# A change to a kernel

A Trainium2 kernel in raw Bass. Each change is traced through the code before it is run; then its result is given, and at the end why.

## The inputs

From the reference program:

~~~python
D_MODEL = 1024
BATCH = 1
SEQ = 256
DEPTH = 2
N_MIXERS = 2
ROPE_THETA = 500000.0
ROT_DIM = 16
Q_BLOCK = 128
NORM_EPS = 1e-6
NEG_INF = -1e30
DA_HEAD_DIM = 64
DA_V_DIM = 2 * DA_HEAD_DIM
DA_HEADS = D_MODEL // DA_V_DIM
NSA_HEAD_DIM = 64
NSA_HEADS = D_MODEL // NSA_HEAD_DIM
NSA_KV_GROUPS = 2
NSA_HEADS_PER_GROUP = NSA_HEADS // NSA_KV_GROUPS
NSA_CMP_BLOCK = 32
NSA_CMP_STRIDE = 16
NSA_CMP_HIDDEN = 4 * NSA_HEAD_DIM
NSA_SEL_BLOCK = 64
NSA_TOP_N = 16
NSA_WINDOW = 512
NSA_FORCE = 1e4
NSA_IN_DIM = NSA_HEADS * NSA_HEAD_DIM + 6 * NSA_KV_GROUPS * NSA_HEAD_DIM + 3 * NSA_HEADS
MOE_GROUPS = 4
MOE_EXPERTS_PER_GROUP = 8
MOE_EXPERTS = MOE_GROUPS * MOE_EXPERTS_PER_GROUP
MOE_TOP_K = 2
MOE_HIDDEN = D_MODEL // 4
N_MEM = 256
MLSTM_HEADS = 4
MLSTM_HEAD_DIM = D_MODEL // 16
MLSTM_WIDTH = MLSTM_HEADS * MLSTM_HEAD_DIM
MLSTM_CHUNK = 64
MLSTM_CONV = 4
CONF_CHANNELS = D_MODEL // 4
CONF_KERNEL = 31
FOX_HEADS = 8
FOX_HEAD_DIM = D_MODEL // 16
FOX_BLOCK = 128
def setup_inputs(seed=0):
    out = dict(first_inputs(seed))
    for name, value in second_inputs(seed + 1).items():
        if name != "x":
            out[name + "_2"] = value
    return out
def setup_inputs(seed=0):
    import zlib
    import numpy as np
    out = dict(_drawn_inputs(seed))
    spreads = {}
    factors = {'nsa_cmp_pos': 4.171,
     'nsa_cmp_b1': 8.0,
     'moe_b_group': 4.867,
     'moe_b_expert': 2.715,
     'mlstm_conv_b_2': 3.1,
     'mlstm_b_i_2': 64.0,
     'conf_ln_w_2': 3.873,
     'conf_ln_b_2': 2.941,
     'norm_xattn_w_2': 4.175,
     'norm_mem_w_2': 3.564,
     'norm_final_w_2': 8.416,
     'norm_ffn_w_2': 3.726}
    for name, (base, spread) in spreads.items():
        noise = np.random.default_rng([zlib.crc32(name.encode()), seed]).standard_normal(out[name].shape)
        drawn = base * np.exp(spread * noise) if base else spread * noise
        out[name] = __import__('jax').numpy.asarray(drawn.astype(out[name].dtype))
    for name, factor in factors.items():
        out[name] = (out[name] * factor).astype(out[name].dtype)
    return out
~~~

## The kernel

This version passes the check below. Parts that the changes do not touch are left out, as marked.

~~~python
import math
from contextlib import ExitStack
import numpy as np
import concourse.bass as bass
from concourse import mybir
P = 128
D = 1024
T = 256
KC = D // P
NTILE = 256
HID = 256
NEG = -1e30
# ... lines 13 to 29 left out
NFREE = 2048
SETS_ADA = 2 * 6 * D // NFREE
ADA_IN = {"a0": [(1, -2, 2), (1, -1, 4), (1, 0, 6), (1, 1, 8), (2, 3, 3), (2, 4, 6), (2, 5, 8)],
          "a1": [(4, j - 2, j + 1) for j in range(8)] + [(5, j + 8, j + 1) for j in range(8)]}
# ... lines 34 to 53 left out
CONSTS = [("ident", P), ("mean_d", P), ("invfreq", 1), ("eps", 1), ("halfpi", 1), ("mean_128", P), ("mean_64", P),
# ... lines 55 to 62 left out
NCONST = _at
# ... lines 64 to 119 left out
RUNS = [("ada0", "diff_q", "diff_k", "diff_v", "ada1", "ada2", "diff_o", "ada3"), "m0",
        ("nsa_kv", "nsa_q", "cmp", "ada4", "ada5", "nsa_o"), "m1",
        ("mix_in0", "x_v0", "x_k0", "mix_o0", "x_q0", "x_o0", "d0", "mix_in1", "x_v1", "x_k1", "mix_o1", "x_q1",
         "x_o1"), "m2"]
UNITS = {"m0": 9 * LEAD + 9, "m1": 9 * LEAD + 9, "m2": 3 * M2}
# ... lines 125 to 147 left out
def build(nc, t):
    ctx = ExitStack()
    with ctx:
# ... lines 151 to 153 left out
        def S(name):
            if name not in sems:
                sems[name] = ctx.enter_context(nc.semaphore(name))
            return sems[name]
        CON = sb("CON", [P, NCONST])
# ... lines 159 to 204 left out
        NTH = {"m0": 0, "m1": 1, "m2": 2}
        SETS = {"m0": E1, "m1": E1, "m2": E2}
# ... lines 207 to 243 left out
        PSB = [ctx.enter_context(nc.psum_tensor(f"B{i}", [P, 512], F32)) for i in range(8)]
# ... lines 245 to 249 left out
        ADA_COLS = [PSB[1] if i >= 4 else PSB[0] for i in range(SETS_ADA)]
        TAIL_BIG = [False, True, False, True, False, False]
        LNMEAN, LNVAR = PSB[7][:, T:2 * T], PSB[3][:, T:2 * T]
        def con(name, n=None, rows=P):
            a = CAT[name]
            return CON[0:rows, a:a + (n or dict(CONSTS)[name])]
        def col(name, i=0):
            return COLS[:, COL[name] + i:COL[name] + i + 1]
        ident = con("ident")
# ... lines 259 to 304 left out
        def out_bank(tag, p, u):
            pairs = ATTENDED[tag]
            if tag == "a1":
# ... lines 308 to 310 left out
        STAGES = [("a0", diff_pairs()), ("a1", nsa_pairs()), ("ml0", ml_pairs()), ("fx0", fox_pairs()), ("xt0", x_pairs()),
# ... lines 312 to 319 left out
        def score_banks(tag, p):
            return [PSB[0], PSB[3]] if tag == "a1" and p % 2 else [PSB[4], PSB[5]]
# ... lines 322 to 330 left out
        def mods(layer, part, c=None):
# ... lines 332 to 335 left out
        NORMS = {"n0": (X, H, AG[:, 0, :], mods(0, 0)), "m0": (X, H, AG[:, 1, :], mods(0, 3)),
                 "n1": (X, H, AG[:, 2, :], mods(1, 0)), "m1": (X, H, AG[:, 3, :], mods(1, 3)),
# ... lines 338 to 343 left out
        ORDER = ["n0", "m0", "n1", "m1", "f1", "x0", "mem", "xa0", "d0", "x1", "xa1", "m2", "y"]
        FILLED = ["n0", "m0", "n1", "m1", "f1", "x0", "mem", "mem0", "xa0", "d0", "x1", "mem1", "xa1", "m2", "y"]
# ... lines 346 to 349 left out
        BEFORE_NORM = {"diff_o": "m0", "nsa_o": "m1", "mix_o0": "xa0", "x_o0": "d0", "mix_o1": "xa1", "x_o1": "m2"}
# ... lines 351 to 355 left out
        ADA_ROWS = [PT[:, 0, :, :].rearrange("p a t -> p (a t)") if i == 0 else KVTF if i == 3 else SQF[:, 0:512]
                    for i in range(SETS_ADA)]
# ... lines 358 to 364 left out
        CYCLE = {"m0": [("mem", "pre", "low"), ("high", 0, 1), (2, 3, "sq"), (4, 5, 6), ("h", 7, 8), (9, 10, 11)],
                 "m1": [("mem", "pre", "low"), ("high", 0, 1), (2, 3, 4), (5, 6, 7), (8, 9, 10), (11, "sq", "h")]}
        NCYC = len(CYCLE["m0"])
# ... lines 368 to 390 left out
        def _(sp):
            for i in range(4):
                n = sum(k for _, k in ROW_TILES[i])
                sp.dma_start(SQ[0:n, i, 0:P], t[f"rows{i}"]).then_inc(S("rows_in"), 16)
            sp.dma_start(CON[:, 0:NFIRST], t["consts"][:, 0:NFIRST]).then_inc(S("con_in"), 16)
# ... lines 396 to 427 left out
            def wait_lent(tag, u):
# ... lines 429 to 432 left out
                elif u in ("low", "high"):
                    a = {"m0": "a0", "m1": "a1", "m2": "xt1"}[tag]
# ... lines 435 to 460 left out
            def load_triples(tag, src):
# ... lines 462 to 470 left out
                if tag == "m1":
# ... lines 472 to 477 left out
                sp.wait_ge(S("plan"), NTH[tag] + 1)
                final = sp.value_load(ITEMS[0:1, 1:2], min_val=1 + TAIL, max_val=W2 - 1)
                with sp.Fori(0, final) as before:
                    first = sp.value_load(FIRST[0:1, bass.ds(before + 1, 1)], min_val=0, max_val=3 * M2 * (E2 - 1))
                    for u, (c, part) in enumerate(order):
                        load_item(tag, before + 1, u, src[bass.ds(first + (3 * c + part), 1)].rearrange("a p n -> p (a n)"))
            def load_rest():
                sp.dma_start(CON[:, NFIRST:], t["consts"][:, NFIRST:]).then_inc(S("rest_in"), 16)
                sp.dma_start(SMW[:, :], t["small"]).then_inc(S("rest_in"), 16)
                sp.dma_start(RB[:, :, :].rearrange("p a b -> p (a b)"),
                             t["route_b"].to_broadcast([P, 108])).then_inc(S("rest_in"), 16)
                sp.dma_start(PB[:, :], t["pre_b"]).then_inc(S("rest_in"), 16)
                sp.dma_start(W2D[:, :, :, :].rearrange("p a b c -> p (a b c)"), t["cmp_w2"]).then_inc(S("rest_in"), 16)
            for run in RUNS:
                if run == "m2":
                    load_wide(run, t["wf3"])
                elif isinstance(run, str):
                    load_triples(run, t["wf0"] if run == "m0" else t["wf1"])
                else:
                    for name in run:
                        if name == "d0":
                            for c, part in chunk_order(M2):
                                load_unit("d0", (c, part), t["wf2"][3 * c + part])
                        elif name.startswith("ada"):
                            for k in range(KC):
                                load_unit(name, k, t["ada"][KC * int(name[3:]) + k])
                        else:
                            load_group(name)
                            if name == "diff_q":
                                load_rest()
            for r in range(4):
                sp.wait_ge(S("y_out"), r + 1)
                sp.dma_start(t["out"].rearrange("(s p) d -> p s d", p=P)[:, :, r * T:(r + 1) * T],
                             YTOK[:, :, r * T:(r + 1) * T]).then_inc(S("out_done"), 16)
            sp.wait_ge(S("out_done"), 64)
        @block.tensor
        def _(pe):
            def mm(out, lhsT, rhs, start, stop, **kw):
                return nc.tensor.matmul(out, lhsT, rhs, start=start, stop=stop, **kw)
            pe.wait_ge(S("con_in"), 16)
            pe.wait_ge(S("rows_in"), 64)
            for i in range(4):
                n = sum(k for _, k in ROW_TILES[i])
                last = nc.tensor.transpose(PSB[3][:, i * P:i * P + n], SQ[0:n, i, 0:P], ident[0:n, 0:n])
            last.then_inc(S("cols_mm"), 1)
            def turn_in(r):
                src = V if r < 4 else OTOK
                for c in range(2):
                    for s in range(2):
                        cc = 2 * (r % 4) + c
# ... lines 528 to 533 stand in the diff
                if k == 0 and i >= 1:
                    pe.wait_ge(S("ada_copied"), i)
                if k == 0 and i == 5:
                    pe.wait_ge(S("mods"), 5)
                for j in range(4):
                    last = mm(PSB[1][BLK * j:BLK * j + BLK, :], CACT[:, k, :], W[:, slot, 512 * j:512 * j + 512],
                              k == 0, k == KC - 1)
                last.then_inc(S("a_used"), 1)
            def ada_turn(i):
                pe.wait_ge(S("ada_copied"), i + 1)
                if i >= 1:
                    pe.wait_ge(S("mods"), i)
                for b in range(4):
                    last = nc.tensor.transpose(ADA_COLS[i][:, P * b:P * b + P], ADA_ROWS[i][:, P * b:P * b + P], ident)
                last.then_inc(S("ada_cols"), 1)
            def tile_in_two(name, i, src, ks, nk):
                (slot, use), q = USE[AT[name, i]], LIN0[name] + i
                w = W[:, slot, 0:nk * NTILE].rearrange("p (k n) -> p k n", k=nk)
                if ks[0] == 0:
                    pe.wait_ge(S(f"a_in{slot}"), 16 * use)
                    pe.wait_ge(S(f"lin_{OWNER[q - 2]}"), emptied(OWNER[q - 2], q - 2))
                for k in ks:
                    last = mm(PSB[q % 2][:, 0:T], w[:, k, 0:P], src[:, k, :], k == 0, k == nk - 1)
                if ks[-1] == nk - 1:
                    for k in range(nk):
                        last = mm(PSB[q % 2][:, T:2 * T], w[:, k, P:2 * P], src[:, k, :], k == 0, k == nk - 1)
                    last.then_inc(S("a_used"), 1)
            def tile(name, i, src, tokens=False, nk=KC, fresh=None, halfway=None):
                (slot, use), q = USE[AT[name, i]], LIN0[name] + i
                pe.wait_ge(S(f"a_in{slot}"), 16 * use)
                if q >= 2:
                    pe.wait_ge(S(f"lin_{OWNER[q - 2]}"), emptied(OWNER[q - 2], q - 2))
                w = W[:, slot, 0:nk * NTILE].rearrange("p (k n) -> p k n", k=nk)
                for s in range(2):
                    for k in range(nk):
                        if fresh == "heads" and s == 0:
                            pe.wait_ge(S("group_done"), k + 1)
                        elif fresh and s == 0:
                            pe.wait_ge(S("normed"), filled(fresh) - KC + k + 1)
                        o = PSB[q % 2][:, s * T:s * T + T]
                        if tokens:
                            last = mm(o, src[:, k, s * P:s * P + P], w[:, k, :], k == 0, k == nk - 1)
                        else:
                            last = mm(o, w[:, k, s * P:s * P + P], src[:, k, :], k == 0, k == nk - 1)
                    if halfway is not None and s == 0:
                        halfway()
                last.then_inc(S("a_used"), 1)
            def linear(name, src, tokens=False, nk=KC, fresh=None):
                after = BEFORE_NORM.get(name)
                for i in range(NTILES[name]):
# ... lines 584 to 611 left out
            def steps(tag):
                pairs = ATTENDED[tag]
                p0, o0 = BEFORE[tag]
                def scores(p):
                    x = pairs[p]
                    if tag == "a1":
# ... lines 618 to 621 left out
                    bank = score_banks(tag, p)
                    for qt in range(2):
                        kk = x["keys"][qt]
                        for u in range(2):
                            last = mm(bank[u][:, qt * T:qt * T + kk], x["q"][u][:, qt * P:qt * P + P],
                                      x["k"][u][:, 0:kk], True, x["kind"] != "fox")
                        if x["kind"] == "fox":
                            for u in range(2):
                                h = x["h"] + u
                                last = mm(bank[u][:, qt * T:qt * T + kk], con("sel", rows=8)[:, h * P:h * P + P],
                                          PRE[0:8, 9, 0:kk], False, True)
                    if x["kind"] == "ml":
                        for u in range(2):
                            h = x["h"] + u
                            last = mm(MLMASK[u], con("sel", rows=4)[:, h * P:h * P + P],
                                      PRE[0:4, 4, :], True, True)
                    last.then_inc(S("scores"), 1)
                def turn(p):
                    x, a = pairs[p], ATT[:, p % 3]
                    pe.wait_ge(S("weights"), p0 + p + 1)
                    if p:
                        pe.wait_ge(S("turned_out"), p0 + p)
                    for u in x["turns"]:
                        bank = [PSB[6], PSB[2]][u]
                        for kt, kr in enumerate(x["rows"]):
                            for qt in range(2):
                                if full(x, kt, qt):
                                    last = nc.tensor.transpose(bank[0:kr, kt * T + qt * P:kt * T + qt * P + P],
                                                               a[:, u, qt, kt * P:kt * P + kr], ident)
                    last.then_inc(S("turned"), 1)
                def mix(p):
                    x = pairs[p]
                    pe.wait_ge(S("turned_out"), p0 + p + 1)
                    if tag == "a0" and p >= 2:
                        pe.wait_ge(S("group_rms"), 2 * (p - 2) + 1)
                    before = (n_closed(pairs, p - 1) if p else 0) + max(1, len(x["outs"])) - 2
                    if tag == "a1":
                        before += 1
                    if x["first"] and before >= 1:
                        pe.wait_ge(S("outputs"), o0 + before)
                    for kt, kr in enumerate(x["rows"]):
                        q0 = 0 if full(x, kt, 0) else P
                        for u in x["turns"]:
                            last = mm(out_bank(tag, p, u)[x["parts"][u]:x["parts"][u] + x["dv"], q0:T],
                                      x["v"][u][kt], PT[0:kr, u, kt, q0:T], x["first"] and kt == 0,
                                      x["last"] and kt == len(x["rows"]) - 1)
                    last.then_inc(S("mixed"), 1)
                return scores, turn, mix
            def attend(tag):
                scores, turn, mix = steps(tag)
                n = len(ATTENDED[tag])
                scores(0)
                for i, k in ada_units(tag, -1):
                    ada_unit(i, k)
                scores(1)
                for p in range(n):
                    if p + 2 < n:
                        scores(p + 2)
                    for i, k in ada_units(tag, p):
# ... lines 681 to 696 stand in the diff
            def group_mean(tag, matrix, n):
                for r in range(n):
                    pe.wait_ge(S("group_sq"), GROUPED[tag] + r + 1)
                    if r >= 1:
                        pe.wait_ge(S("group_rms"), 2 * (GROUPED[tag] + r) - 1)
                    mm(PSB[3][:, :], con(matrix), SQ[:, 2 * r:2 * r + 2, :].rearrange("p c t -> p (c t)"),
                       True, True).then_inc(S("group_mean"), 1)
            def route(tag, small):
                pe.wait_ge(S("rest_in"), 80)
                a, w = SAT[small]
                for k in range(KC):
# ... lines 708 to 713 stand in the diff
                last.then_inc(S("rl"), 1)
            def ada_route(tag, point):
                if tag == "m0":
                    for k in range(*ADA_ROUTE[point]):
                        ada_unit(3, k)
            def tokens_and_counts(tag):
                sets = SETS[tag]
                for r in range(4):
                    for s in range(2):
                        for c in range(2):
                            last = nc.tensor.transpose(PSB[4 + r][:, s * T + c * P:s * T + c * P + P],
# ... lines 725 to 730 stand in the diff
                mm(PSB[3][:, sets:2 * sets], con("ones"), m0, True, False)
                mm(PSB[3][:, sets:2 * sets], con("tri"), m1, False, True)
                if tag != "m2":
                    mm(PSB[3][0:sets, 3 * sets:3 * sets + 2], m0, con("ones")[:, 0:2], True, False)
                    mm(PSB[3][0:sets, 3 * sets:3 * sets + 2], m1, con("ones")[:, 0:2], False, True)
# ... lines 736 to 741 stand in the diff
                def gather(w):
                    pe.wait_ge(S(f"pick_{tag}"), w + 1)
                    for b in range(2):
                        for k in range(4):
                            for s in range(2):
                                last = mm(PSB[2 + b][:, k * P:k * P + P],
                                          HTOK[:, s, (4 * b + k) * P:(4 * b + k) * P + P],
                                          PICK4[:, s, :, :].rearrange("p i n -> p (i n)"), s == 0, s == 1)
                    last.then_inc(S(f"gath_{tag}"), 1)
                def columns(w):
                    return [(BLK * j, BLK * j + BLK, min(j, 2) if isinstance(w, int) else 2 * (j // 2)) for j in range(4)]
                def gate_up(w, part):
                    units = units3(tag, w, part)
                    pe.wait_ge(*landed3(tag, w, part))
                    for k in range(4):
                        for a, b, j in columns(w):
                            last = mm(PSB[0][a:b, :], HG4[:, 4 * part + k, a:b], units[j][:, 512 * k:512 * k + 512],
                                      part == 0 and k == 0, part == 1 and k == 3)
                    last.then_inc(S(f"f_used_{tag}"), 3)
                def ranks():
                    pe.wait_ge(S("plan_dve"), 3 * NTH[tag] + 1)
                    mm(PSB[7][0:E1, 0:8], con("tri", rows=E1)[:, 0:E1], BS, True, True)
                    mm(PSB[7][0:E1, 8:16], con("ones", rows=E1)[:, 0:E1], BS, True, True).then_inc(S("plan_pe"), 1)
                def by_expert():
                    pe.wait_ge(S("plan_dve"), 3 * NTH[tag] + 2)
                    for i, src in enumerate((POS, CTOK)):
                        for s in range(2):
# ... lines 769 to 774 stand in the diff
                            mm(PSB[7][:, NENT * s:NENT * s + NENT], POSP[:, p, s * P:s * P + P], HOT[:, p, :], p == 0, p == 3)
                    for s in range(2):
                        mm(PSB[7][:, NENT * (2 + s):NENT * (3 + s)], POST[:, T + s * P:T + s * P + P], HOT[:, 4, :], True, True)
                    mm(PSB[7][0:1, 4 * NENT:5 * NENT], con("e3", rows=E1), HOT[:, 4, :], True, True).then_inc(S("plan_pe"), 1)
                def scatter(w):
                    first = isinstance(w, int) and w == 0
                    if first:
                        pe.wait_ge(S("plan"), NTH[tag] + 1)
                    pe.wait_ge(S(f"put_{tag}"), w + 1)
                    for r in range(4):
                        if r % 2 == 0:
                            pe.wait_ge(S(f"ytk_{tag}"), w * 2 + (r // 2 + 1))
                        if r >= 2 or not first:
                            pe.wait_ge(S(f"added_{tag}"), w * 4 + max(r - 1, 0))
                        for c in range(2):
                            k = 2 * r + c
                            last = mm(PSB[7 - r % 2][:, c * T:c * T + T], YTK4[:, k * P:k * P + P], PUT4, True, True)
                        last.then_inc(S(f"spread_{tag}"), 1)
                def triple(w):
                    first = isinstance(w, int) and w == 0
                    pe.wait_ge(S(f"hg_{tag}"), w + 1)
                    gate_up(w, 0)
                    if first:
                        by_expert()
                    gate_up(w, 1)
                    if first:
                        entries()
                    else:
                        scatter(w - 1)
                    pe.wait_ge(S(f"up_{tag}"), w + 1)
                    pe.wait_ge(S(f"pickw_{tag}"), w + 1)
                    if not first:
                        pe.wait_ge(S(f"put_{tag}"), w)
                    for s in range(2):
                        last = nc.tensor.transpose(PSB[1][:, T + s * P:T + s * P + P],
                                                   PICKW4[:, s, :, :].rearrange("p i n -> p (i n)"), ident)
                    last.then_inc(S(f"put_mm_{tag}"), 1)
                    for h in range(2):
                        last = nc.tensor.transpose(PSB[1][:, h * P:h * P + P], ACT4[:, h * P:h * P + P], ident)
                    last.then_inc(S(f"tr_{tag}"), 1)
                    gather(w + 1)
                    units = units3(tag, w, 2)
                    pe.wait_ge(*landed3(tag, w, 2))
                    pe.wait_ge(S(f"at_{tag}"), w + 1)
                    for half in range(2):
                        for h in range(2):
                            for a, b, j in columns(w):
                                c = 1024 * h + 512 * half
                                last = mm(PSB[4 + half][a:b, :], AT4[:, h, a:b], units[j][:, c:c + 512], h == 0, h == 1)
                    last.then_inc(S(f"f_used_{tag}"), 3)
# ... lines 825 to 833 left out
            def moe_wide(tag):
# ... lines 835 to 861 left out
                def turn(w, c, many, before):
# ... lines 863 to 867 left out
                    for q in range(3 if many else 2):
                        last = nc.tensor.transpose(PSB[2 + c % 2][:, q * P:q * P + P], GU[:, c % 2, q * P:q * P + P], ident)
# ... lines 870 to 899 left out
                def put(w):
                    pe.wait_ge(S(f"pickw_{tag}"), w + 1)
                    for q in range(2):
                        for s in range(2):
                            last = nc.tensor.transpose(PSB[6][:, q * T + s * P:q * T + s * P + P], PICKW[:, q, s, :], ident)
# ... lines 905 to 919 left out
                                      False, True, **({"tile_position": (BLK * (k // 2), 0)} if k // 2 == 3 else {}))
# ... lines 921 to 994 left out
                        gate_up(c + 1)
                    down(c)
            def cmp_mlps():
                pe.wait_ge(S("cmpz"), 2)
                for half in range(2):
                    for kv in range(2):
                        slot, use = USE[AT["cmp", 2 * kv + half]]
                        pe.wait_ge(S(f"a_in{slot}"), 16 * use)
                    for m in range(8 * half, 8 * half + 8):
                        for kv in range(2):
                            slot, use = USE[AT["cmp", 2 * kv + half]]
                            z = CMPZ[:, kv].rearrange("p a t -> p (a t)").rearrange("p (m n) -> p m n", m=16)
                            for s in range(2):
                                a, b = BLK * (2 * kv + s), T * (m % 8) + s * P
                                last = mm(PSB[6][a:a + BLK, 0:P], z[:, m, :], W[:, slot, b:b + P], m == 0, m == 15)
                    last.then_inc(S("a_used"), 1 if half == 0 else 3)
                pe.wait_ge(S("cmpz"), 3)
                nc.tensor.transpose(PSB[6][:, P:2 * P], H1ROWS, ident).then_inc(S("cmp_out"), 1)
                pe.wait_ge(S("h1g"), 1)
                for s in range(2):
                    last = mm(PSB[3][:, 0:30], W2D[:, 0, s, :], H1G[:, 0, s, :], s == 0, s == 1)
                for g in range(2):
                    for s in range(2):
                        last = mm(PSB[3][0:15, 64 + 64 * g:128 + 64 * g], H1G[:, 1, s, 15 * g:15 * g + 15],
                                  W2D[:, 1, s, 0:64], s == 0, s == 1)
                last.then_inc(S("cmp_out"), 1)
            pe.wait_ge(S("x_in"), 16)
            for r in range(4):
                turn_in(r)
            norm("n0")
            pe.wait_ge(S("cact"), 1)
            for k in range(KC):
                ada_unit(0, k)
            ada_turn(0)
            tile("diff_q", 0, H, fresh="n0")
            for i in range(1, 4):
                tile("diff_q", i, H)
            pe.wait_ge(S("rest_in"), 80)
            linear("diff_k", H)
            for i in range(4):
                tile("diff_v", i, H, tokens=True)
                rope("r0", rope_pairs(0), (2 * i, 2 * i + 1))
            pe.wait_ge(S("lin_act"), emptied("act", LIN0["diff_v"] + 3))
            for i, k in ada_units("a0", -2):
                ada_unit(i, k)
            pe.wait_ge(S("rope_use"), 8)
            attend("a0")
            linear("diff_o", O, fresh="heads")
            ada_route("m0", "normed")
            route("m0", "route0")
# ... lines 1045 to 1050 stand in the diff
                if i:
                    rope("r1", rope_pairs(1), (i - 1, ))
            a, w = SAT["gates"]
            for k in range(KC):
                last = mm(PSB[2][0:w, T:2 * T], SMW[:, a + k * w:a + k * w + w], H[:, k, :], k == 0, k == KC - 1)
            last.then_inc(S("gates_mm"), 1)
            rope("r1", rope_pairs(1), (3, 4, 5))
            pe.wait_ge(S("gates_out"), 1)
            for s in range(2):
                last = nc.tensor.transpose(PSB[2][:, s * 64:s * 64 + w], GATET[0:w, s * P:s * P + P], ident[0:w, 0:w])
            last.then_inc(S("gates_tr"), 1)
            cmp_mlps()
            pe.wait_ge(S("rope_use"), 14)
            for b in range(2):
                for kt in range(2):
                    last = nc.tensor.transpose(PSB[7][:, (2 * b + kt) * P:(2 * b + kt) * P + P],
                                               K[:, 3 + 2 * b, kt * P:kt * P + P], ident)
            last.then_inc(S("kvt_mm"), 1)
            pe.wait_ge(S("lin_act"), emptied("act", LIN0["nsa_q"] + 3))
            for i, k in ada_units("a1", -2):
                ada_unit(i, k)
            pe.wait_ge(S("cmp_kv"), 2)
            pe.wait_ge(S("kvt"), 1)
# ... lines 1074 to 1079 stand in the diff
            for k in range(KC):
                last = mm(PSB[2][:, 0:T], GAIN2[:, k:k + 1].to_broadcast([P, P]), SQ[:, k, :], k == 0, k == KC - 1)
            last.then_inc(S("mean_sq"), 1)
            pe.wait_ge(S("x_in"), 32)
            for r in range(4, 8):
                turn_in(r)
            for l in range(2):
                if l:
                    norm("x1")
                inn = f"mix_in{l}"
                a, w = SAT[f"pre{l}"]
                for k in range(KC):
                    pe.wait_ge(S("normed"), filled(f"x{l}") - KC + k + 1)
                    for r, (c0, c1) in enumerate(((0, 4), (4, 8), (8, 16))):
                        last = mm(PSB[2][BLK * r:BLK * r + c1 - c0, 0:T], SMW[:, a + k * w + c0:a + k * w + c1], H[:, k, :],
                                  k == 0, k == KC - 1)
                last.then_inc(S("pre_mm"), 1)
                for i in range(4):
                    tile(inn, i, H)
                    if l == 0 and i == 0:
                        norm("mem")
                pe.wait_ge(S("pre_rows"), l + 1)
                for r in range(2):
                    for s in range(2):
                        last = nc.tensor.transpose(PSB[6][:, (2 * r + s) * 4:(2 * r + s) * 4 + 4],
                                                   PRE[0:4, 5 + r, s * P:s * P + P], ident[0:4, 0:4])
# ... lines 1106 to 1111 stand in the diff
                tile(inn, 6, H)
                scores(1)
                pe.wait_ge(S("mcol"), 2 * l + 2)
                turn(0)
                tile(inn, 7, H)
                turn(1)
                mix(0)
                tile(inn, 8, H)
                mix(1)
                tile(inn, 9, H)
                scores, turn, mix = steps(f"fx{l}")
                pe.wait_ge(S("lin_act"), emptied("act", LIN0[inn] + 8))
                scores(0)
                tile(inn, 10, H, tokens=True)
                scores(1)
                group_mean(f"gm{l}", "mean_64", 1)
                tile(inn, 11, H, tokens=True)
                pe.wait_ge(S("lin_act"), emptied("act", LIN0[inn] + 9))
                scores(2)
                turn(0)
                tile(f"x_v{l}", 0, H, tokens=True, fresh=f"mem{l}")
                scores(3)
                pe.wait_ge(S("lin_act"), emptied("act", LIN0[inn] + 11))
                mix(0)
                turn(1)
                tile(f"x_v{l}", 1, H, tokens=True)
                mix(1)
                turn(2)
                pe.wait_ge(S("conv"), l + 1)
                pe.wait_ge(S("outputs"), outputs_of(f"fx{l}", 1))
                for c in range(2):
                    last = mm(LNMEAN, con("mean_256"), LNM[:, c, :], c == 0, c == 1)
                last.then_inc(S("ln_mm"), 1)
                tile(f"x_k{l}", 0, H)
                pe.wait_ge(S("ln_sq"), l + 1)
                mix(2)
                turn(3)
                pe.wait_ge(S("outputs"), outputs_of(f"fx{l}", 2))
                for c in range(2):
                    last = mm(LNVAR, con("mean_256"), SQ[:, 6 + c, :], c == 0, c == 1)
                last.then_inc(S("ln_mm"), 1)
                tile(f"x_k{l}", 1, H)
                pe.wait_ge(S("ln_rs"), 2 * l + 1)
                mix(3)
                pe.wait_ge(S("outputs"), outputs_of(f"fx{l}", 4))
                pe.wait_ge(S("cat"), 2 * l + 2)
                linear(f"mix_o{l}", O)
                scores, turn, mix = steps(f"xt{l}")
                def scores_of_the_first():
                    pe.wait_ge(S("lin_dve"), emptied("dve", LIN0[f"x_q{l}"]))
                    scores(0)
# ... lines 1163 to 1172 stand in the diff
                tile_in_two(f"x_o{l}", 1, O, (0, 1), 4)
                mix(1)
                pe.wait_ge(S("outputs"), outputs_of(f"xt{l}", 4))
                tag = "d0" if l == 0 else "m2"
                tile_in_two(f"x_o{l}", 0, O, (2, 3), 4)
                tile_in_two(f"x_o{l}", 1, O, (2, 3), 4)
                tile(f"x_o{l}", 2, O, nk=4)
                tile(f"x_o{l}", 3, O, nk=4)
                mean_along(tag, 2)
                mean_along(tag, 3)
# ... lines 1183 to 1188 stand in the diff
                pe.wait_ge(S("squares"), 4 * (nth("y") - 1) + j + 1)
                for k in (2 * i, 2 * i + 1):
                    last = mm(PSB[3][:, 0:T], con("mean_d"), SQ[:, k, :], k == 0, k == KC - 1)
            last.then_inc(S("mean_sq"), 1)
            for r in range(4):
                pe.wait_ge(S("normed"), filled("y") - KC + 2 * r + 2)
                for s in range(2):
                    for c in range(2):
                        last = nc.tensor.transpose(PSB[4 + r][:, s * T + c * P:s * T + c * P + P],
                                                   H[:, 2 * r + c, s * P:s * P + P], ident)
                last.then_inc(S("y_tr"), 1)
        @block.scalar
        def _(act):
            fn = nc.scalar.activation
            def lin(name, i, out, func=ACT.Copy):
                act.wait_ge(S("a_used"), AT[name, i] + 1)
                fn(out, two(PSB[(LIN0[name] + i) % 2][:, :]), func).then_inc(S("lin_act"), 1)
            def inverse_root(out, mean, name, count):
                fn(out, mean, ACT.Ln, bias=con("eps")).then_inc(S(name), 1)
                act.wait_ge(S(name), 2 * count - 1)
                fn(out, out, ACT.Exp, scale=-0.5).then_inc(S(name), 1)
            def norm_root(tag):
                act.wait_ge(S("mean_sq"), nth(tag))
                inverse_root(RS[:, 1 if tag == "mem" else 0, :], PSB[3][:, 0:T], "rms", nth(tag))
            def root_tables():
                nc.scalar.add_instruction(mybir.InstLoadActFuncSet(
                    name=nc.get_next_instruction_name(), act_func_set_id=LN_AND_EXP, ins=[], outs=[]))
            def norm_shift(tag):
                _, dst, _, shift = NORMS[tag]
                if shift is not None:
                    for c in range(KC):
                        act.wait_ge(S("scaled"), shifted(tag) + c + 1)
                        fn(dst[:, c, :], SQ[:, c, :], ACT.Identity, bias=shift[:, c:c + 1]).then_inc(
                            S("normed"), 1)
            def norm(tag):
                norm_root(tag)
                norm_shift(tag)
            def copy_in(r):
                act.wait_ge(S("x_tr"), r + 1)
                dst = X if r < 4 else MEM
                fn(dst[:, 2 * (r % 4):2 * (r % 4) + 2, :], two(PSB[4 + r % 4][:, :]), ACT.Copy).then_inc(
                    S("x_cp"), 1)
            def ada_copy(i):
                act.wait_ge(S("a_used"), AT[f"ada{i}", KC - 1] + 1)
                if i >= 1:
                    act.wait_ge(S("ada_cols"), i)
                fn(ADA_ROWS[i], PSB[1][:, :], ACT.Copy).then_inc(S("ada_copied"), 1)
            def steps(tag):
                pairs = ATTENDED[tag]
# ... lines 1238 to 1254 left out
                def transposed(p):
# ... lines 1256 to 1259 left out
                    for u in x["turns"]:
                        bank = [PSB[6], PSB[2]][u]
                        for kt, kr in enumerate(x["rows"]):
                            q0 = 0 if full(x, kt, 0) else P
                            last = fn(PT[0:kr, u, kt, q0:T], bank[0:kr, kt * T + q0:kt * T + T], ACT.Copy)
# ... lines 1265 to 1272 left out
            def attend(tag):
# ... lines 1274 to 1277 left out
                for p in range(n):
# ... lines 1279 to 1282 left out
                    if tag == "a0" and p >= 2:
# ... lines 1284 to 1287 left out
                if tag == "a0":
                    head_root(n - 2)
                outputs(n - 1)
                if tag == "a0":
# ... lines 1292 to 1314 left out
            def moe_triples(tag):
# ... lines 1316 to 1335 left out
                if tag == "m0":
# ... lines 1337 to 1343 left out
            def moe_wide(tag):
# ... lines 1345 to 1355 left out
                def item(w, many, before=None, final=False):
                    if before is not None:
                        put(before)
                    for c in range(n):
# ... lines 1360 to 1364 left out
                        bank = PSB[2 + c % 2]
                        last = fn(A1[:, c % 2, :, 0:FEW],
                                  bank[:, 0:256].rearrange("p (h g n) -> p h g n", h=2, g=2)[:, :, 0, :], ACT.Silu)
                        if many:
                            last = fn(A1[:, c % 2, :, FEW:CAP],
                                      bank[:, 256:320].rearrange("p (h n) -> p h n", h=2), ACT.Silu)
# ... lines 1371 to 1404 left out
            for i in range(4):
                n = sum(k for _, k in ROW_TILES[i])
# ... lines 1407 to 1429 left out
            attend("a0")
            norm("m0")
            route("m0")
            moe_triples("m0")
# ... lines 1434 to 1454 left out
            attend("a1")
            norm("m1")
            route("m1")
            moe_triples("m1")
# ... lines 1459 to 1563 left out
        def _(pool):
# ... lines 1565 to 1593 left out
        def _(dve):
# ... lines 1595 to 1622 left out
            def ada_take(i):
# ... lines 1624 to 1629 left out
                ins.then_inc(S("mods"), 1)
                dve.wait_ge(S("mods"), i + 1)
# ... lines 1632 to 1635 left out
            def rope(tag, pairs):
                for r, (x, _) in enumerate(pairs):
# ... lines 1638 to 1641 left out
            def steps(tag):
                pairs = ATTENDED[tag]
                p0, o0 = BEFORE[tag]
                def front(p):
# ... lines 1646 to 1649 left out
                    bank = score_banks(tag, p)
                    if x["kind"] == "cmp":
                        few, top = a[:, :, :, 0:15], MX[:, p % 2, :, :]
                        for u in range(2):
                            ins = v.scalar_tensor_tensor(out=a[:, u, :, 0:15], in0=two(bank[u][:, :])[:, :, 0:15], scalar=x["scale"],
# ... lines 1655 to 1660 left out
                    for u in range(2):
                        for qt in range(2):
# ... lines 1663 to 1665 left out
                            else:
                                ins = v.tensor_tensor_reduce(
                                    out=a[:, u, qt, 0:kk], in0=bank[u][:, qt * T:qt * T + kk], in1=x["mask"][qt],
# ... lines 1669 to 1716 left out
            def attend(tag):
# ... lines 1718 to 1725 left out
                for p in range(len(pairs)):
                    if tag == "a0" and p >= 2:
                        head_square(p - 2)
                    if tag == "a0" and p >= 3:
# ... lines 1730 to 1734 left out
            def head_square(h):
                dve.wait_ge(S("outputs"), outputs_of("a0", h + 1))
# ... lines 1737 to 1743 left out
            def residual(name, i, gate=None):
                dve.wait_ge(S("a_used"), AT[name, i] + 1)
                bank = PSB[(LIN0[name] + i) % 2]
                if gate is None:
                    ins = v.tensor_tensor(X[:, 2 * i:2 * i + 2, :], two(bank[:, :]), X[:, 2 * i:2 * i + 2, :],
                                          ALU.add)
                else:
                    for s in range(2):
                        c = 2 * i + s
                        ins = v.scalar_tensor_tensor(out=X[:, c, :], in0=bank[:, s * T:s * T + T],
# ... lines 1754 to 1818 left out
            def combine(tag):
                ne = E2 if tag == "m2" else E1
                dve.wait_ge(S("rx"), {"m0": 2, "m1": 4, "m2": 5}[tag])
# ... lines 1822 to 1837 left out
            def add_to_x(r, gate):
                bank = PSB[7 - r % 2]
                if gate is None:
                    return v.tensor_tensor(X[:, 2 * r:2 * r + 2, :], two(bank[:, :]), X[:, 2 * r:2 * r + 2, :], ALU.add)
                for s in range(2):
                    c = 2 * r + s
                    ins = v.scalar_tensor_tensor(out=X[:, c, :], in0=bank[:, s * T:s * T + T],
# ... lines 1845 to 1849 left out
            def moe_triples(tag, gate):
# ... lines 1851 to 1972 left out
                if tag == "m1":
# ... lines 1974 to 1979 left out
            def moe_wide(tag):
# ... lines 1981 to 2086 left out
                def up(w, c, many, before):
# ... lines 2088 to 2092 left out
                    bank = PSB[2 + c % 2]
                    ins = v.tensor_tensor(A2[:, c % 2, :, 0:FEW], A1[:, c % 2, :, 0:FEW],
                                          bank[:, 0:256].rearrange("p (h g n) -> p h g n", h=2, g=2)[:, :, 1, :], ALU.mult)
                    if many:
                        ins = v.tensor_tensor(A2[:, c % 2, :, FEW:CAP], A1[:, c % 2, :, FEW:CAP],
                                              bank[:, 320:384].rearrange("p (h n) -> p h n", h=2), ALU.mult)
# ... lines 2099 to 2189 left out
            attend("a0")
# ... lines 2191 to 2195 left out
            for i in range(4):
                residual("diff_o", i, mods(0, 2))
            norm_apply("m0")
            route("m0", 0, 36)
            moe_triples("m0", mods(0, 5))
# ... lines 2201 to 2228 left out
            attend("a1")
            for i in range(4):
                residual("nsa_o", i, mods(1, 2))
            norm_apply("m1")
            route("m1", 1, 36)
            moe_triples("m1", mods(1, 5))
# ... lines 2235 to 2352 left out
def constants():
    c = {n: np.zeros((P, k), np.float32) for n, k in CONSTS}
    i = np.arange(P)
    c["ident"][i, i] = 1.0
# ... lines 2357 to 2385 left out
    return np.concatenate([c[n] for n, _ in CONSTS], axis=1)
# ... lines 2387 to 2396 left out
    both = np.stack([w.reshape(e, KC, P, m, HID) for w in (gate, up)], axis=4)
# ... lines 2398 to 2400 left out
def lay_out(x):
# ... lines 2402 to 2412 left out
    for i, names in enumerate(ROW_TILES):
        a[f"rows{i}"] = np.concatenate([rows[n] for n, _ in names])
# ... lines 2415 to 2447 left out
    a["ada"] = x["ada_w"].reshape(2, KC, P, 3, NFREE).transpose(0, 3, 1, 2, 4).reshape(SETS_ADA * KC, P, NFREE)
# ... lines 2449 to 2465 left out
~~~

## The check

Each version is built for the chip and then run in the instruction-level simulator with its race detector on. The run must end, and the outputs must be finite and agree with the reference within bounds. A version can fail by a data race, a semaphore race, a deadlock, NaN or inf, wrong values, a read of memory that it has not written, or a refusal by the build. The simulator fills memory that was never written with NaN and refuses most reads of bytes that still belong to an earlier tile.

## Change 1, to the kernel above

~~~diff
--- before.py
+++ after.py
@@ -528,6 +528,9 @@
                         last = nc.tensor.transpose(PSB[4 + r % 4][:, c * T + s * P:c * T + s * P + P],
                                                    src[:, s, cc * P:cc * P + P], ident)
                 last.then_inc(S("x_tr"), 1)
+            def keep_clock(bank, n):
+                for _ in range(n):
+                    mm(PSB[bank][:, 0:T], ident, CON[:, 0:T], True, True)
             def ada_unit(i, k):
                 slot, use = USE[AT[f"ada{i}", k]]
                 pe.wait_ge(S(f"a_in{slot}"), 16 * use)
@@ -681,16 +684,26 @@
                         ada_unit(i, k)
                     for i in ada_ended(tag, p - 2):
                         ada_turn(i)
+                    if tag == "a0" and p >= n - 2:
+                        keep_clock(6, 2)
+                    if tag == "a1" and p >= n - 3:
+                        pe.wait_ge(S("mods"), SETS_ADA)
+                        keep_clock(1, 2)
                     if tag == "a0" and p >= 2:
                         head_mean(p - 2)
                     if p:
                         mix(p - 1)
                     turn(p)
+                keep_clock(6 if tag == "a0" else 1, 2)
                 if tag == "a0":
                     head_mean(n - 2)
                 mix(n - 1)
                 if tag == "a0":
+                    keep_clock(6, 2)
                     head_mean(n - 1)
+                    keep_clock(6, 2)
+                else:
+                    keep_clock(1, 2)
             def head_mean(h):
                 pe.wait_ge(S("group_sq"), h + 1)
                 mm(HEADSQ[h % 2], con("mean_128"), SQ[:, 2 + h % 4, :], True, True).then_inc(S("group_mean"), 1)
@@ -708,6 +721,8 @@
                     pe.wait_ge(S("normed"), filled(tag) - KC + k + 1)
                     last = mm(PSB[2][0:w, 0:T], SMW[:, a + k * w:a + k * w + w], H[:, k, :], k == 0, k == KC - 1)
                 last.then_inc(S("rl_mm"), 1)
+                if tag != "m0":
+                    keep_clock(1, 1)
                 pe.wait_ge(S("rl_out"), NTH[tag] + 1)
                 for s in range(2):
                     last = nc.tensor.transpose(LOGITS[s][:, 0:w], LGT[0:w, s * P:s * P + P], ident[0:w, 0:w])
@@ -725,6 +740,8 @@
                                                        H[:, 2 * r + c, s * P:s * P + P], ident)
                     last.then_inc(S("htok_mm"), 1)
                 ada_route(tag, "tokens")
+                if tag != "m0":
+                    keep_clock(1, 5 if tag == "m1" else 2)
                 pe.wait_ge(S("mask"), NTH[tag] + 1)
                 m0, m1 = MASK[:, 0, 0:sets], MASK[:, 1, 0:sets]
                 mm(PSB[3][:, 0:sets], con("tri"), m0, True, True)
@@ -736,6 +753,8 @@
                 mm(PSB[3][:, 2 * sets:3 * sets], con("ones"), m0, True, False)
                 mm(PSB[3][:, 2 * sets:3 * sets], con("ones"), m1, False, True).then_inc(S("count"), 1)
                 ada_route(tag, "counts")
+                if tag != "m0":
+                    keep_clock(1, 3)
                 pe.wait_ge(S("htok"), 4 * NTH[tag] + 4)
             def moe_triples(tag):
                 tokens_and_counts(tag)
@@ -769,6 +788,8 @@
                             last = nc.tensor.transpose(PSB[7][0:E1, i * T + s * P:i * T + s * P + P], src[:, s, :], ident)
                     last.then_inc(S("plan_pe"), 1)
                 def entries():
+                    if tag == "m1":
+                        keep_clock(7, 2)
                     pe.wait_ge(S("plan_dve"), 3 * NTH[tag] + 3)
                     for s in range(2):
                         for p in range(4):
@@ -1045,6 +1066,7 @@
             moe_triples("m0")
             ada_turn(3)
             norm("n1")
+            keep_clock(7, 4)
             linear("nsa_kv", H, fresh="n1")
             for i in range(4):
                 tile("nsa_q", i, H)
@@ -1074,6 +1096,7 @@
             attend("a1")
             pe.wait_ge(S("outputs"), outputs_of("a1", 8))
             linear("nsa_o", O)
+            keep_clock(1, 4)
             route("m1", "route1")
             moe_triples("m1")
             norm("f1")
@@ -1106,6 +1129,7 @@
                 last.then_inc(S("mcol_mm"), 1)
                 tile(inn, 4, H, tokens=True)
                 tile(inn, 5, H)
+                keep_clock(4, 4)
                 pe.wait_ge(S("qk_ml"), 4 * l + 4)
                 scores, turn, mix = steps(f"ml{l}")
                 scores(0)
@@ -1163,10 +1187,12 @@
                 tile(f"x_q{l}", 0, H, fresh=f"xa{l}")
                 mean_along(f"xa{l}", 3)
                 tile(f"x_q{l}", 1, H, halfway=scores_of_the_first)
+                keep_clock(6, 4)
                 turn(0)
                 pe.wait_ge(S("lin_dve"), emptied("dve", LIN0[f"x_q{l}"] + 1))
                 scores(1)
                 mix(0)
+                keep_clock(6, 5)
                 pe.wait_ge(S("outputs"), outputs_of(f"xt{l}", 2))
                 tile_in_two(f"x_o{l}", 0, O, (0, 1), 4)
                 turn(1)
@@ -1183,6 +1209,7 @@
                 if l == 0:
                     ffn(tag, M2)
                 else:
+                    keep_clock(1, 3)
                     route(tag, "route2")
                     moe_wide(tag)
             for j, i in enumerate((0, 2, 1, 3)):
~~~

### Trace

1. Hunks in order.
 - New `keep_clock(bank, n)`: n matmuls into `PSB[bank][:, 0:T]` (128 partitions, columns 0 to 255), from `ident` and `CON[:, 0:T]`, no wait and no increment.
 - `attend`: bank 6 for a0 and bank 1 for a1, with a wait `mods >= SETS_ADA`.
 - `route`, `tokens_and_counts`: bank 1 when the tag is not m0.
 - `entries`: bank 7, twice, m1 only.
 - After `norm("n1")`: bank 7, four times.
 - After `linear("nsa_o", O)`: bank 1, four times.
 - Before `qk_ml`: bank 4, four times.
 - Around `turn(0)` and `mix(0)` of xt: bank 6.
 - Before `route2`: bank 1, three times.

2. Operands of `keep_clock`. `CONSTS` begins with `ident` (128 columns) and `mean_d` (128), so `CON[:, 0:256]` exists. Both arrive by DMA. The first call is in `attend("a0")`, after `pe.wait_ge(S("con_in"), 16)` and `pe.wait_ge(S("rest_in"), 80)`, so the operand is written whatever `NFIRST` is. The output is 256 fp32 columns, half a bank, written by TensorE into PSUM. Start and stop are both True, so each call is its own group. On trn2 the start flag clears the written-bits of the whole bank on the quadrants the matmul writes, here all of them, so an open group in the same bank would lose its sum; each site below is also checked for that.

3. a0, bank 6. Iteration p runs `keep_clock(6, 2)`, then `mix(p - 1)` with `pe.wait_ge(S("turned_out"), p0 + p)`, then `turn(p)`. Does `turn(p - 1)` leave unread data in bank 6? `bank = [PSB[6], PSB[2]][u]` for u in `x["turns"]`: with u = 0 present, ACT's copy out of bank 6 would be unordered with the filler, since the wait comes after it. `diff_pairs()` is left out, so whether a0 turns through bank 6 or only bank 2 is not visible. No verdict rests here.

4. a1, bank 1, and the new wait. `ADA_IN["a1"]` ends with `(5, j + 8, j + 1)` for j = 7, point 15, so `ada_turn(5)` is issued at p = 17 through `ada_ended(tag, p - 2)`. The wait `mods >= 6` (`SETS_ADA` = 2·6·1024/2048 = 6) first stands at p = n − 3. For all of ada5 to be turned in this loop n is at least 18. Could the wait precede `ada_turn(5)`? Only if n < 20; `nsa_pairs()` is left out, though 8 pairs in three branches would give 24 and p = 21. `ada_turn` also stands before the filler within an iteration, so equality at p = 17 would be harmless. Bank 1's readers in a1 that are printed are the ACT `ada_copy` and the takes of `ADA_COLS[4]` and `ADA_COLS[5]` that `mods` counts; the wait covers them all.

5. After `linear("nsa_o", O)`, bank 1 holds an odd-numbered tile that DVE's `residual` reads. Is it read before the filler? `BEFORE_NORM["nsa_o"]` is m1, and the mean for m1 has to be issued inside `linear`, because `route` next waits on `normed`. That mean consumes squares of X, which follow the residuals. The body of `linear` is partly left out, but nothing printed opposes this. The `route2` site is plainer: `mean_along(tag, 2)` and `mean_along(tag, 3)` stand right before it.

6. `route` and `tokens_and_counts`, bank 1. With m0 the passing code runs `ada_unit(3, k)` at points "normed", "tokens" and "counts", and that writes all 128 partitions and 512 columns of `PSB[1]`. The last two are also points where m1 and m2 now call the filler, with the same `LOGITS` placement. So `LOGITS` being live in bank 1 would conflict already with the ada units. The counts go to `PSB[3]`, the token transposes to `PSB[4 + r]`. No clash appears.

7. `entries`, m1, bank 7. The order in `triple(0)` is:
 - `gate_up(0, 0)`;
 - `by_expert()`, which waits `plan_dve >= 3*1 + 2 = 5`, transposes `POS` and `CTOK` into `PSB[7][0:E1, i * T + s * P:...]`, and ends with `last.then_inc(S("plan_pe"), 1)`;
 - `gate_up(0, 1)`;
 - `entries()`.

 With i = 0, s = 0 and 1, the `POS` transposes fill columns 0 to 255 on partitions 0 to E1 − 1; with i = 1 the `CTOK` ones fill 256 to 511.

8. Who reads those columns, and what tells TensorE that the read is over? The increment on `plan_pe` announces them to a consumer, and the answer is `plan_dve = 6`. Before this change the first line of `entries` was `pe.wait_ge(S("plan_dve"), 3 * NTH[tag] + 3)`, i.e. 6, and only after it did TensorE write bank 7 again: `mm(PSB[7][:, NENT * s:...], POSP..., HOT...)`. The operands of those matmuls (`POSP`, `POST`, `HOT`) are what the plan step makes in between.

9. The filler stands in front of that wait: `if tag == "m1": keep_clock(7, 2)` and then `pe.wait_ge(S("plan_dve"), 6)`. It writes `PSB[7][:, 0:256]`, the very columns of the transposed `POS`.

10. Does some wait between `by_expert` and the filler close this? Between them is only `gate_up(0, 1)`: `pe.wait_ge(*landed3(tag, w, part))`, a wait for weights, then matmuls into `PSB[0]` and the increment of `f_used_m1`. A weight's arrival says nothing of the plan's read of bank 7. TensorE's own earlier wait was `plan_dve >= 5`, which precedes the transposes. So no semaphore orders the consumer's read of bank 7 before the overwrite.

11. Is time a protection? `gate_up(0, 1)` takes a while, but an order by duration is not an order. The Trainium skill's PSUM page says that TensorE writing a bank and quadrant while another engine reads it is a collision error, whichever columns are touched. Partitions 0 to E1 − 1 lie inside the 128 the filler writes, so the quadrants also coincide. Should the filler land first, the consumer would read columns of constants instead of positions.

12. Remaining sites. After `norm("n1")`, bank 7 was last used by the m0 scatters, whose adds precede the squares that norm consumes. In xt, `keep_clock(6, 5)` follows `mix(0)`, whose `turned_out` wait covers bank 6's turn(0) data. `keep_clock(6, 4)` before `turn(0)` comes after the fx pairs were mixed with the same kind of wait. `keep_clock(4, 4)` sits before `scores(0)` of ml; on l = 0 bank 4's last printed writer was `turn_in`, whose data the norm has consumed.

13. Weighing. The m1 site in `entries` rests mostly on printed lines, the plan step's read being inferred from `plan_pe` and `plan_dve`: a write of bank 7 columns 0 to 255 on TensorE, unordered with the read by the plan step of the same bytes, on every schedule. Bank 6 in a0 would be the same kind of fault if it is one. No deadlock follows, because the filler neither waits nor increments there. The forecast is a data race on `PSB[7]`.

Verdict before the run: it fails with a data race (chance of passing: 5 in 100).

### Result

The version failed with a data race.

~~~text
PsumBankConflict: PSUM bank conflict (core 0): PE WRITE(B7) and the earlier DVE READ(B7) both use PSUM bank 7, partitions 0-31, and nothing orders them: the earlier instruction is DVE instruction #937 and engine PE is only synchronized with DVE instructions through #913.
Prior Instruction I-16682 : DVE TensorCopy wait:S[plan_pe]>=5 out=[dt.float32@BIG_set+6144:[[8192, 32], [1, 512]]] in=[dt.float32@B7_set:[[512, 32], [1, 512]]]  update:S[dve_done]++1
Current Instruction I-5121 :  PE Matmult out=[dt.float32@B7_set:[[512, 128], [1, 256]]] in=[dt.float32@CON_set:[[2826, 128], [1, 256]], dt.float32@CON_set:[[2826, 128], [1, 128]]] start_tensor_calc=True stop_tensor_calc=True tile_size=(128, 128) tile_position=(0, 0) 
~~~

## Trying a fix

Steps 7 to 10 found this: DVE instruction #937 copies B7 after `plan_pe` >= 5, PE knows DVE only through #913, and `keep_clock(7, 2)` overwrites B7. The filler needs a bank with no pending reader; bank 1 keeps it ahead of the `plan_dve` wait.

~~~diff
--- before.py
+++ after.py
@@ -790,5 +790,5 @@
                 def entries():
                     if tag == "m1":
-                        keep_clock(7, 2)
+                        keep_clock(1, 2)
                     pe.wait_ge(S("plan_dve"), 3 * NTH[tag] + 3)
                     for s in range(2):
~~~

Bank 1 last took the filler of `tokens_and_counts`; the printed work up to `entries` uses banks 0, 2, 3 and 7. The transposes into `PSB[1]` come later on TensorE, so no group or unread result is overwritten. No semaphore count or space changes. The left-out lines and the later fillers in banks 1, 4 and 6, which this run may not have reached, remain the risk; a pass is likely. Chance of passing: 88 in 100.

The patched version passed the check.

The pass confirms that the checker finds no conflict in bank 1 or in the other fillers as they stand; the patched version was not run on a chip. The patch cures the fault: the filler leaves bank 7, adds no wait, and still stands ahead of the `plan_dve` wait, so nothing of the change is given up. That no reader of bank 1 is pending rests partly on left-out lines, as the forecast allowed.

## Why change 1 failed

The rule, from the message and the Trainium skill's PSUM page, is that two engines on one bank and quadrant need an ordering. Before the change, the wait for `plan_dve` at 6 gave it: it stood before TensorE's next write of bank 7. By that page a chip can suffer too, with a collision error and wrong reads if they overlap; by the code, positions are overwritten if the filler lands first (not run).

The trace in hindsight. The forecast was right, and by the real cause. Steps 7 to 11 decided it and hold; the pivot is step 10's "TensorE's own earlier wait was `plan_dve >= 5`, which precedes the transposes". Step 2 says that each site is also checked for an open accumulation group, and no later step speaks of one. Step 3 on bank 6 and the pair count of 24 in step 4 rested on left-out lines; step 4's count was a guess. Step 5 leaned on the partly hidden body of `linear`. The patched version keeps all those fillers unchanged, so the simulator finds no conflict in them; that settles nothing about the chip.

To carry over. When a dummy matmul is put in front of an existing wait, check whether that wait is what releases the PSUM bank it writes: list the last reads and writes of that bank by other engines, and see whether a semaphore value that TensorE has already waited for covers each of them.
